# A change to a kernel

A Trainium2 kernel in Tile. Each change is traced through the code before it is run; then its result is given, and at the end why.

## The inputs

From the reference program:

~~~python
D_MODEL = 1024
BATCH = 1
SEQ = 512
DEPTH = 2
M_HEADS = 4
M_HEAD_DIM = 256
M_WIDTH = M_HEADS * M_HEAD_DIM
M_CHUNK = 128
CONV_WIDTH = 5
ATT_SLOTS = 8
ATT_HEAD_DIM = 64
ATT_PATTERNS = ((128, 1), (512, 4), (2048, 16))
N_PATTERNS = 3
ATT_HEADS = ATT_SLOTS * N_PATTERNS
ATT_WIDTH = ATT_HEADS * ATT_HEAD_DIM
ATT_OUT = ATT_SLOTS * ATT_HEAD_DIM
D_FF = -(-8 * D_MODEL // (3 * 256)) * 256
DN_ALPHA = (2 * DEPTH) ** 0.25
DN_BETA = (8 * DEPTH) ** -0.25
LN_EPS = 1e-5
NEG = -1e30
IN_SECTIONS = (2 * M_WIDTH, M_WIDTH, M_WIDTH, 4 * M_HEADS, 3 * ATT_WIDTH, 2 * D_MODEL)
N_IN = sum(IN_SECTIONS)
HEAD_DIM = 64
EPS = 1e-6
LRU_WIDTH = D_MODEL // 2
LRU_BLOCKS = 8
LRU_BLOCK = LRU_WIDTH // LRU_BLOCKS
LRU_CONV = 4
LRU_C = 8.0
SB_HEADS = 8
SB_WIDTH = SB_HEADS * HEAD_DIM
Q_BLOCK = 128
N_EVEN_SPLITS = 5
SWA_HEADS = D_MODEL // HEAD_DIM
SWA_KV_HEADS = 4
SWA_GROUP = SWA_HEADS // SWA_KV_HEADS
WINDOW = 128
D_FF_2 = 2816
FFN_CONV = 3
N_EVEN = (DEPTH + 1) // 2
def setup_inputs(seed=0):
    out = dict(first_inputs(seed))
    for name, value in second_inputs(seed + 1).items():
        if name != "x":
            out[name + "_2"] = value
    return out
def setup_inputs(seed=0):
    import zlib
    import numpy as np
    out = dict(_drawn_inputs(seed))
    spreads = {}
    factors = {'conv_w': 5.983,
     'conv_b': 64.0,
     'gn_w': 8.0,
     'b_ada': 5.513,
     'norm_mix_g_2': 8.0,
     'norm_ffn_g_2': 7.621,
     'ev_conv_b_2': 4.595,
     'ev_ba_2': 8.0,
     'ev_bx_2': 8.0,
     'ev_qn_g_2': 8.0,
     'ev_kn_g_2': 21.799,
     'od_qn_g_2': 24.319,
     'od_kn_g_2': 28.196,
     'od_sinks_2': 64.0,
     'ffn_conv_b_2': 8.0}
    for name, (base, spread) in spreads.items():
        noise = np.random.default_rng([zlib.crc32(name.encode()), seed]).standard_normal(out[name].shape)
        drawn = base * np.exp(spread * noise) if base else spread * noise
        out[name] = __import__('jax').numpy.asarray(drawn.astype(out[name].dtype))
    for name, factor in factors.items():
        out[name] = (out[name] * factor).astype(out[name].dtype)
    return out
~~~

## The kernel

This version passes the check below. Parts that the changes do not touch are left out, as marked.

~~~python
# ... lines 1 to 6 stand in the diff
from concourse import mybir
F32 = mybir.dt.float32
F32R = mybir.dt.float32r
AF = mybir.ActivationFunctionType
ALU = mybir.AluOpType
PSUM = bass.MemoryType.PSUM
P = 128
T = 512
D = 1024
KD = D // P
FF = 2816
KF = FF // P
DEPTH = 2
ALPHA = (2 * DEPTH) ** 0.25
LN_EPS = 1e-5
RMS_EPS = 1e-6
NBLK = 4176
CHUNK = 16
NCHUNK = NBLK // CHUNK
# ... lines 26 to 30 left out
HALVES = (slice(0, 256), slice(256, 512))
BIG = 1e30
QK0, V0, O0, GT0, AT0, BR0 = 0, 2048, 3072, 4096, 4112, 8720
def vec_layout():
    cols, at = {}, 0
    def put(name, n):
        nonlocal at
        cols[name] = at
        at += n
# ... lines 40 to 64 left out
VCOL, NVEC = vec_layout()
def vec_array(i):
    out = np.zeros((P, NVEC), np.float32)
    def put(name, v):
        v = np.asarray(v).reshape(-1, P).T
        out[:, VCOL[name]:VCOL[name] + v.shape[1]] = v
# ... lines 71 to 80 left out
        for sec, at in ((0, 0), (2, 32), (1, 64), (3, 96)):
# ... lines 82 to 102 left out
CST = {"sum": 0, "mean": 128, "ones": 256, "ident": 288, "bones": 416, "mf": 544, "mb": 672, "swa": 800, "strict": 1056}
# ... lines 104 to 108 left out
    def put(name, v, n=128, at=0):
        c[:, CST[name] + at:CST[name] + at + n] = v
# ... lines 111 to 176 left out
HP = (slice(0, 64), slice(64, 128))
class Mean:
    def __init__(self, m, pool, tag):
        self.m = m
        self.rows = pool.tile([P, T], F32, name=tag)
        self.last = {}
    def half(self, k, ap, hs):
        m, g = self.m, k % 4
        mm = m.nc.tensor.matmul(self.rows[32 * g:32 * g + 32, hs], m.cst("ones", 32), ap[:, hs], start=k < 4, stop=k >= 4,
                                tile_position=(0, 32 * g))
# ... lines 187 to 195 stand in the diff
class Total:
    def __init__(self, m):
        self.m = m
        self.acc = m.get()
        self.first = self.last = None
    def add(self, k, ap, hs):
        eng = self.m.nc.vector
        if k == 0:
            self.first = ap
        elif k < KD - 1:
            a = self.acc.f[:, hs]
            eng.tensor_tensor(out=a, in0=self.first[:, hs] if k == 1 else a, in1=ap[:, hs], op=ALU.add)
        else:
            self.last = ap
    def spread(self, tmp, hs):
        m, nc = self.m, self.m.nc
        b = m.pst.tile([P, T], F32, name="t")
        nc.tensor.matmul(b[:, hs], m.cst("mean"), self.acc.f[:, hs], start=True, stop=False)
        nc.tensor.matmul(b[:, hs], m.cst("mean"), self.last[:, hs], start=False, stop=True)
        return b
# ... lines 216 to 228 stand in the diff
    def term(self, k, hs, bias=0.0):
        m = self.m
        if self.kind == "ln":
            return self.r[k].f
        if k not in self.hold:
            self.hold[k] = m.get()
        sq = self.hold[k].f
        m.nc.scalar.activation(sq[:, hs], self.r[k].f[:, hs], AF.Square, bias=bias)
        return sq
# ... lines 238 to 243 left out
    def whole(self, k):
        self.start(True)
        self.sum.add(k, self.term(k, slice(0, T)), slice(0, T))
# ... lines 247 to 250 left out
        if k == KD - self.tails - 1:
            self.m.load_rsqrt(self.r[k].f[:, 0:1])
    def tail(self, k, hs):
        self.sum.add(k, self.term(k, hs), hs)
    def half(self, k, hs, bias=0.0):
        self.start(False)
        self.sum.half(k, self.term(k, hs, bias), hs)
        self.free(k)
    LEAD = {"ln": (11, 4), "rms": (5, 0)}
# ... lines 260 to 276 stand in the diff
            return
# ... lines 278 to 289 stand in the diff
    def out(self, k, hs):
        m, nc = self.m, self.m.nc
        sc, sh = self.cols[0][:, k:k + 1], self.cols[1][:, k:k + 1]
        us = m.get()
        t, h = us.f[:, hs], self.u[k].h
        nc.vector.scalar_tensor_tensor(out=t, in0=self.r[k].f[:, hs], scalar=sc, in1=self.y.f[:, hs], op0=ALU.mult, op1=ALU.mult)
        nc.scalar.activation(h.r[:, hs], t, AF.Identity, bias=sh, scale=1.0)
        nc.vector.scalar_tensor_tensor(out=self.u[k].l.r[:, hs], in0=t, scalar=sh, in1=h.f[:, hs],
                                       op0=ALU.add, op1=ALU.subtract)
        m.put(us)
    def residual(self, k):
        m, nc = self.m, self.m.nc
# ... lines 302 to 319 stand in the diff
class Chain:
    def __init__(self, m, r, last):
        self.m, self.r = m, r
        self.ln = Norm(m, r, "ln", None, (m.vec("ln2_g1", 0, 8), m.vec("ln2_b1", 0, 8)))
        self.rms = last["n"] = m.rms_norm(0, 0, r)
        self.out = self.rms.out
    def lead(self):
        return self.ln.lead()
    def set_tails(self, n):
        return self.ln.set_tails(n)
    def whole(self, k):
        self.ln.whole(k)
    def tail(self, k, hs):
        self.ln.tail(k, hs)
    def mean(self, hs):
        self.ln.mean(hs)
    def squares(self, hs, n):
        self.ln.squares(hs, n)
    def scale(self, hs):
        nc, (g, b) = self.m.nc, self.ln.res
        self.ln.scale(hs)
        for k in range(KD):
            t = self.r[k].f[:, hs]
            nc.vector.scalar_tensor_tensor(out=t, in0=t, scalar=g[:, k:k + 1], in1=self.ln.y.f[:, hs], op0=ALU.mult, op1=ALU.mult)
            self.rms.half(k, hs, b[:, k:k + 1])
            nc.scalar.activation(t, t, AF.Identity, bias=b[:, k:k + 1], scale=1.0)
        self.rms.scale(hs)
# ... lines 347 to 349 left out
    def done(self):
        self.ln.done()
        self.rms.done()
class Model:
    def __init__(self, ctx, tc, ins, out, dbg=None, stop=None):
        self.tc, self.nc, self.ins, self.out, self.dbg_out, self.stop = tc, tc.nc, ins, out, dbg, stop
        self.plan = []
        pool = lambda name, bufs, **kw: ctx.enter_context(tc.tile_pool(name=name, bufs=bufs, **kw))
        self.cp = pool("cp", 1)
        self.wtp = pool("wtp", 2)
        self.whp = pool("whp", 5)
        self.adp = pool("adp", 2)
        self.drp = pool("drp", 2, space=bass.MemoryType.DRAM)
        self.sm = pool("sm", 4)
        self.pacc = pool("pacc", 3, space=PSUM)
        self.pss = pool("pss", 2, space=PSUM)
        self.pst = pool("pst", 1, space=PSUM)
        self.pso = pool("pso", 2, space=PSUM)
        self.slots = pool("slots", 1)
        self.freeq = deque(range(NSLOT))
        self.peak = NSLOT
        self.late = []
        self.flip = 0
# ... lines 373 to 378 stand in the diff
        return Slot(i, self.slots.tile([P, T], F32R if rounded else F32, name=f"slot{i}", tag=f"slot{i}"), rounded)
    def put(self, *slots):
        for s in slots:
            if isinstance(s, HL):
                self.freeq.append(s.h.i)
                self.freeq.append(s.l.i)
            elif isinstance(s, (list, tuple)):
                self.put(*s)
            else:
                self.freeq.append(s.i)
    def hl(self):
        return HL(self.get(True), self.get(True))
    def small(self, n, tag, bufs=None):
        return self.sm.tile([P, n], F32, name=tag, tag=tag, **({} if bufs is None else {"bufs": bufs}))
    def dbg(self, name, aps):
        if self.dbg_out is not None and name in self.dbg_out:
            for k, ap in enumerate(aps):
# ... lines 396 to 415 stand in the diff
    def proj(self, name, l, c, xs, k0=0):
        nc = self.nc
        if (name, l, c) in self.ready:
            return self.ready.pop((name, l, c))
        acc = self.pacc.tile([P, T], F32, name="acc")
        n = len(xs)
        for k in range(n):
            wh, wl = self.block(name, l, k0 + k, c)
            nc.tensor.matmul(acc, wh, xs[k].h.r, start=k == 0, stop=False)
            nc.tensor.matmul(acc, wh, xs[k].l.r, start=False, stop=False)
            nc.tensor.matmul(acc, wl, xs[k].h.r, start=False, stop=k == n - 1)
        return acc
    def proj_tokens(self, name, l, c, xs):
        nc = self.nc
        ws = []
        for k in range(len(xs)):
            n = len(self.plan) % UNIT * P
            self.block(name, l, k, c)
            self.block(name, l, k, c + P)
            ws.append((self.wh[:, n:n + 2 * P], self.wl[:, n:n + 2 * P]))
        accs = []
        for a in range(2):
            accs.append(self.pacc.tile([P, T], F32, name="acc"))
            last = None
            for b in range(2):
                acc, jj = accs[a][:, 256 * b:256 * b + 256], slice((2 * a + b) * P, (2 * a + b + 1) * P)
                for k, (wh, wl) in enumerate(ws):
                    m = nc.tensor.matmul(acc, xs[k].h.r[:, jj], wh, start=k == 0, stop=False)
                    if k == 0:
                        self.behind(m, last)
# ... lines 446 to 452 stand in the diff
                for a in range(len(specs))]
# ... lines 454 to 460 stand in the diff
                if (a, k) not in blks:
                    blks[a, k] = self.block(*specs[a][:2], k0 + k, specs[a][2])
                (wh, wl), acc = blks[a, k], accs[a]
                m = nc.tensor.matmul(acc[:, hs], wh, xs[k].h.r[:, hs], start=k == 0, stop=False)
                if k == 0:
                    self.behind(m, last[a])
                nc.tensor.matmul(acc[:, hs], wh, xs[k].l.r[:, hs], start=False, stop=False)
                last[a] = nc.tensor.matmul(acc[:, hs], wl, xs[k].h.r[:, hs], start=False, stop=k == n - 1)
                yield hs, a, k == n - 1, acc
    def fetch(self, specs):
        self.fetched = [(sp, [self.block(*sp[:2], k, sp[2]) for k in range(KD)]) for sp in specs]
    def begin(self, xs):
        accs = [self.pacc.tile([P, T], F32, name="acc") if a < 3 else self.pso.tile([P, T], F32, name="o")
                for a in range(len(self.fetched))]
        for k in range(KD):
            for acc, (sp, blks) in zip(accs, self.fetched):
                wh, wl = blks[k]
                self.nc.tensor.matmul(acc, wh, xs[k].h.r, start=k == 0, stop=False)
                self.nc.tensor.matmul(acc, wh, xs[k].l.r, start=False, stop=False)
                self.nc.tensor.matmul(acc, wl, xs[k].h.r, start=False, stop=k == KD - 1)
                self.ready[sp] = acc
    def behind(self, later, earlier):
        if earlier is not None:
# ... lines 484 to 489 stand in the diff
        return copy
    def vec(self, name, k=0, n=1):
        a = VCOL[name] + k
        return self.vecs[:, a:a + n]
    def cst(self, name, n=128):
        a = CST[name]
        return self.sums[:, a:a + n] if a < CST["ident"] else self.consts[:, a - CST["ident"]:a - CST["ident"] + n]
    def evac(self, out, in_):
        self.flip ^= 1
        if self.flip:
            self.nc.scalar.copy(out, in_)
        else:
# ... lines 502 to 517 stand in the diff
        nc.gpsimd.memset(self.eps[:, 1:2], RMS_EPS)
        zero = self.cp.tile([P, 1], F32, name="zero")
        nc.gpsimd.memset(zero, 0.0)
        self.zero = zero.to_broadcast([P, T])
# ... lines 522 to 537 stand in the diff
                nc.vector.tensor_scalar(out=v, in0=v, scalar1=0.5, scalar2=None, op0=ALU.mult)
        for name in ("eba", "ebx"):
            v = self.vec(name, 0, 4)
            nc.vector.tensor_scalar(out=v, in0=v, scalar1=0.5, scalar2=None, op0=ALU.mult)
        for name in ("eqg", "okg"):
            v = self.vec(name)
# ... lines 544 to 549 stand in the diff
        for blk in range(2):
            for l in range(DEPTH):
                self.adac[blk, l] = self.cp.tile([P, 48], F32, name=f"ada{blk}{l}")
        self.vn = [self.cp.tile([P, 4, 258], F32R, name=f"vn{k}") for k in range(2)]
        for k in range(2):
            col = self.small(4, "vcol")
# ... lines 556 to 561 stand in the diff
        bias = f"b_ada{l}" if blk == 0 else f"ada_b{l}"
        ad = self.adac[blk, l]
        for g in groups:
            accs = []
            for n in range(4):
                acc = self.get()
                for q in range(4):
                    wt = self.adp.tile([P, 2, T], F32, name="wada")
                    nc.sync.dma_start(out=wt, in_=w[4 * g + n, q])
                    for j in range(2):
                        k = 2 * q + j
                        c = self.csil[:, 8 * blk + k:8 * blk + k + 1]
                        if k == 0:
                            nc.vector.tensor_scalar(out=acc.f, in0=wt[:, j, :], scalar1=c, scalar2=None, op0=ALU.mult)
                        else:
                            nc.vector.scalar_tensor_tensor(out=acc.f, in0=wt[:, j, :], scalar=c, in1=acc.f,
                                                           op0=ALU.mult, op1=ALU.add)
                accs.append(acc)
                if n < 3:
                    yield
            rows = self.pss.tile([P, T], F32, name="s")
            for n, acc in enumerate(accs):
                nc.tensor.matmul(rows[32 * n:32 * n + 32, :], self.cst("ones", 32), acc.f, start=True, stop=True,
                                 tile_position=(0, 32 * n))
            self.put(accs)
            rs = self.get()
            yield
            nc.scalar.copy(rs.f, rows)
            cols = self.pst.tile([P, T], F32, name="t")
            for c in range(4):
                nc.tensor.transpose(cols[:, c * P:(c + 1) * P], rs.f[:, c * P:(c + 1) * P], self.ident)
            c0 = 16 * g
            nc.vector.tensor_tensor(out=ad[:, c0:c0 + 16].rearrange("p (n c) -> p n c", n=4),
                                    in0=cols.rearrange("p (c n e) -> p n c e", c=4, n=4)[:, :, :, 0],
                                    in1=self.vec(bias, c0, 16).rearrange("p (n c) -> p n c", n=4), op=ALU.add)
            sc = ad[:, 8:16] if g == 0 else ad[:, 32:40]
            if g != 1:
                nc.vector.tensor_scalar(out=sc, in0=sc, scalar1=1.0, scalar2=None, op0=ALU.add)
            if blk == 0 and g != 0:
                gt = ad[:, 16:24] if g == 1 else ad[:, 40:48]
# ... lines 602 to 613 stand in the diff
                nc.tensor.matmul(rows[32 * g:32 * g + 32, 0:256], self.csil[:, k:k + 1].to_broadcast([P, 32]),
                                 wt.f[:, 256 * j:256 * j + 256], start=k < 4, stop=k >= 4, tile_position=(0, 32 * g))
# ... lines 616 to 621 stand in the diff
        by = lambda ap: ap.rearrange("p (n f) -> p f n", n=2)[:, f]
        nc.vector.tensor_tensor(out=by(self.adac[0, 0][:, 0:16]), in0=t[:, 0:2], in1=by(self.vec("b_ada0", 0, 16)), op=ALU.add)
        self.put(rs)
    def background(self, n=1):
        for _ in range(n):
            while self.jobs:
                try:
                    next(self.jobs[0])
                    break
                except StopIteration:
                    self.jobs.popleft()
# ... lines 633 to 635 left out
    def rstd(self, var, eps, y, a, hs, with_ln=False):
        nc = self.nc
        col = self.eps[:, 0:1] if eps == LN_EPS else self.eps[:, 1:2]
        y, a, var = y.f[:, hs], a.f[:, hs], var[:, hs]
        if with_ln:
            self.behind(nc.scalar.activation(a, var, AF.Ln, bias=col, scale=1.0), self.table)
            nc.scalar.activation(y, a, AF.Exp, scale=-0.5)
        else:
            self.last_rsqrt = nc.scalar.activation(y, var, AF.Abs_reciprocal_sqrt, bias=col, scale=1.0)
# ... lines 645 to 647 left out
    def load_rsqrt(self, dep):
        t = self.small(1, "arsd")
        return self.nc.scalar.activation(t, dep, AF.Abs_reciprocal_sqrt, bias=1.0, scale=0.0)
    def conv(self, acc, out, taps, bias):
        nc = self.nc
        centre = [w for d, w in taps if d == 0][0]
        nc.scalar.activation(out, acc, AF.Identity, bias=bias, scale=centre)
# ... lines 655 to 660 left out
    def mlstm_gates(self, l, u):
        nc = self.nc
        acc = self.proj("w_in", l, "gates", u)
        bg = self.vec(f"bg{l}")
        it, ft, tmp, b = self.get(), self.get(), self.get(), self.get()
# ... lines 666 to 669 left out
        nc.scalar.activation(tmp.f[h64], tmp.f[h64], AF.Exp, scale=-1.0)
        nc.scalar.activation(tmp.f[h64], tmp.f[h64], AF.Ln, bias=1.0)
# ... lines 672 to 690 left out
        for src, dst in ((c, ccol), (m, ecol)):
# ... lines 692 to 700 left out
    def mlstm_head(self, l, hd, u, gates):
        nc = self.nc
        dr, ccol, ecol = gates
        rows = [self.get(), self.get()]
# ... lines 705 to 707 left out
        for m in (2 * hd, 2 * hd + 1, 8 + 2 * hd, 8 + 2 * hd + 1):
            acc = self.proj("w_in", l, QK0 + m * P, u)
            y, th = self.get(), self.get()
# ... lines 711 to 720 left out
        for a, acc in enumerate(self.proj_tokens("w_in", l, V0 + 2 * hd * P, u)):
# ... lines 722 to 734 left out
        for j in range(4):
# ... lines 736 to 742 left out
            for d in range(2):
                plain, diag = nb[d]
# ... lines 745 to 787 left out
        rs = self.small(4, "rs")
        nc.gpsimd.tensor_tensor(out=rs, in0=ve, in1=self.mhalf, op=ALU.pow)
        og = []
        for n in range(2):
            acc = self.proj("w_in", l, O0 + (2 * hd + n) * P, u)
            th = self.get()
# ... lines 794 to 803 left out
        res = []
# ... lines 805 to 815 left out
    def attention_pair(self, l, sp, u):
# ... lines 817 to 820 left out
        acc = self.proj("w_in", l, base, u)
        q0 = [self.query(acc, x, 0.125) for x in range(2)]
        acc = self.proj("w_in", l, base + 1536, u)
        k0 = [self.keys(acc, x, False) for x in range(2)]
        acc = self.proj("w_in", l, base + 3072, u)
# ... lines 826 to 847 left out
        for x in range(2):
            c1 = AT0 + 512 + sp * P + 64 * x
# ... lines 850 to 857 left out
            src = acc.rearrange("p (i b a) -> p a b i", a=4, b=4)
# ... lines 859 to 876 left out
        cols = lambda ap, x, i: ap.rearrange("p (x y i) -> p x y i", x=2, y=2)[:, x, :, i]
# ... lines 878 to 947 left out
        nc.tensor.transpose(t[0:16, 0:P], ls, self.ident)
# ... lines 949 to 953 left out
        for y, dst in enumerate((l0, w)):
# ... lines 955 to 959 left out
        nc.vector.tensor_tensor(out=nt(d.f), in0=nr(w.f), in1=nt(l0.f), op=ALU.subtract)
        nc.scalar.activation(d.f, d.f, AF.Tanh, scale=0.5)
        nc.gpsimd.tensor_tensor(out=w.f, in0=o12s.f, in1=o0s.f, op=ALU.subtract)
        nc.vector.scalar_tensor_tensor(out=w.f, in0=d.f, scalar=1.0, in1=w.f, op0=ALU.add, op1=ALU.mult)
        nc.vector.scalar_tensor_tensor(out=o0s.f, in0=w.f, scalar=0.5, in1=o0s.f, op0=ALU.mult, op1=ALU.add)
        self.put(l0, w, d, o12s)
        return o0s
# ... lines 967 to 972 stand in the diff
            self.residuals(3)
        self.dbg(f"hm{l}", [s.f for s in hm])
        ob = [self.attention_pair(l, sp, u) for sp in range(4)]
        self.dbg(f"ob{l}", [s.f for s in ob])
        hmp = []
        for s in hm:
            pr = self.hl()
            self.split(s.f, pr)
            self.put(s)
            hmp.append(pr)
        ya = []
        for m in range(8):
            if m >= 2:
                self.background()
            acc = self.proj("w_in", l, BR0 + m * P, u)
            th = self.get()
            nc.scalar.activation(th.f, acc, AF.Tanh, scale=0.5)
            acc = self.proj("w_a", l, m * P, hmp)
            nc.vector.scalar_tensor_tensor(out=th.f, in0=th.f, scalar=1.0, in1=acc, op0=ALU.add, op1=ALU.mult)
            ya.append(th)
# ... lines 993 to 1000 left out
        for m in range(8):
            self.background()
            acc = self.proj("w_in", l, BR0 + D + m * P, u)
            th = self.get()
# ... lines 1005 to 1015 left out
    def add_proj(self, name, l, xs, g, r, k0=0, norm=None, following=()):
# ... lines 1017 to 1032 left out
        def go(products, count):
            for _ in range(count):
                hs, a, done, acc = next(products)
# ... lines 1036 to 1040 left out
        def sums(products, hs):
            c0, c1 = norm.lead()
# ... lines 1043 to 1048 left out
        first, second = HALVES
# ... lines 1050 to 1059 left out
        ahead = self.proj_halves(following, norm.u, by_input=True)
# ... lines 1061 to 1068 left out
        self.later = self.later[n:]
    def ffn_first(self, l, u, g, r, norm, following):
        nc = self.nc
        for half in range(2):
            gs = []
            for f in range(11 * half, 11 * half + 11):
# ... lines 1075 to 1078 left out
                th, s = self.get(), self.get()
                nc.scalar.activation(th.f, a1, AF.Tanh, scale=0.5)
                nc.vector.scalar_tensor_tensor(out=s.f, in0=th.f, scalar=1.0, in1=a1, op0=ALU.add, op1=ALU.mult)
                nc.vector.tensor_tensor(out=s.f, in0=s.f, in1=a3, op=ALU.mult)
                pr = self.hl()
                self.split(s.f, pr)
                self.put(th, s)
                gs.append(pr)
                if f >= 3:
                    self.residuals(1)
            if half:
                self.put(u)
                self.finish_jobs()
            self.add_proj("w2", l, gs, g, r, 11 * half, norm=norm() if half else None, following=following)
    def first_block(self):
# ... lines 1094 to 1122 stand in the diff
            cols, res = self.ln_cols(f"{which}_g{l}", f"{which}_b{l}", sc, sh, ALPHA)
            last["n"] = Norm(self, r, "ln", cols, res)
            return last["n"]
        for l in range(DEPTH):
            u = norm.u
            self.dbg(f"u{l}", [s.h.f for s in u])
            mg = self.mixer(l, u)
            norm = ln_norm(l, "ln1", A(l, 4), A(l, 3))
            self.add_proj("w_out", l, mg, A(l, 2), r, norm=norm, following=[
                ("w1", l, 0), ("w3", l, 0), ("w1", l, P), ("w3", l, P), ("w1", l, 2 * P)])
            self.dbg(f"r{l}", [s.f for s in r])
            self.jobs.append(self.ada(*((0, 1) if l == 0 else (1, 0)), range(3)))
            if l == 0:
                self.ffn_first(l, norm.u, A(l, 5), r, lambda: ln_norm(0, "ln2", A(1, 1), A(1, 0)),
                               [("w_in", 1, c) for c in ("gates", QK0, QK0 + P)])
                norm = last["n"]
            else:
# ... lines 1140 to 1145 stand in the diff
        C = lambda k: cc[:, 8 * k:8 * k + 8]
        g, b = self.vec(g, 0, 8), self.vec(b, 0, 8)
        nc.vector.tensor_tensor(out=C(0), in0=g, in1=sc1, op=ALU.mult)
        nc.vector.tensor_tensor(out=C(1), in0=b, in1=sc1, op=ALU.mult)
        nc.vector.tensor_tensor(out=C(1), in0=C(1), in1=sh, op=ALU.add)
# ... lines 1151 to 1153 left out
    def rms_norm(self, l, which, x):
        ad = self.adac[1, l]
        cc = self.small(8, "cols2", 2)
        self.nc.vector.tensor_tensor(out=cc, in0=ad[:, 8 + 24 * which:16 + 24 * which],
                                     in1=self.vec(("nmix", "nffn")[which] + str(l), 0, 8), op=ALU.mult)
        return Norm(self, x, "rms", (cc, ad[:, 24 * which:24 * which + 8]))
    def head_norm(self, acc, gain):
        nc = self.nc
        raw, sq, y = self.get(), self.get(), self.get()
        nc.scalar.copy(raw.f, acc)
        nc.scalar.activation(sq.f, acc, AF.Square)
        var = self.pss.tile([P, T], F32, name="s")
        nc.tensor.matmul(var, self.cst("bones"), sq.f, start=True, stop=True)
        self.rstd(var, RMS_EPS, y, sq, slice(0, T), with_ln=True)
# ... lines 1168 to 1176 left out
    def queries(self, acc, gain):
        nc, sq = self.nc, self.get()
        nc.scalar.activation(sq.f, acc, AF.Square)
        var = self.pst.tile([P, T], F32, name="t")
# ... lines 1181 to 1185 left out
        self.rstd(var, RMS_EPS, SmallF(rq), SmallF(t), slice(0, 8), with_ln=True)
        self.put(sq)
        return qa, rq
    def keys(self, src, x, pool=True):
# ... lines 1190 to 1211 left out
        for acc in self.proj_tokens(name, l, c, u):
# ... lines 1213 to 1215 left out
    def lru(self, m, y, n2sp):
        nc = self.nc
        ths = []
        for n, (w, b) in enumerate((("wa", "eba"), ("wx", "ebx"))):
            bd = self.get()
            nc.scalar.dma_start(out=bd.f[:, 0:P], in_=self.ins[w][m])
            z = self.pss.tile([P, T], F32, name="s")
            nc.tensor.matmul(z, bd.f[:, 0:P], y.f, start=True, stop=True)
            th = self.get()
            nc.scalar.activation(th.f, z, AF.Tanh, bias=self.vec(b, m), scale=0.5)
            self.put(bd)
            ths.append(th)
        tau, b = ths
        c, c2 = n2sp[:, m:m + 1], self.n4sp[:, m:m + 1]
        a, w = self.get(), self.get()
        nc.scalar.activation(a.f, tau.f, AF.Exp, bias=c2, scale=c2)
        nc.scalar.activation(tau.f, tau.f, AF.Tanh, bias=c, scale=c)
        nc.vector.scalar_tensor_tensor(out=w.f, in0=a.f, scalar=1.0, in1=tau.f, op0=ALU.add, op1=ALU.mult)
        nc.vector.scalar_tensor_tensor(out=w.f, in0=a.f, scalar=-1.0, in1=w.f, op0=ALU.add, op1=ALU.subtract)
# ... lines 1235 to 1237 left out
        self.put(w)
        return a, tau, b
    def softplus_cols(self):
        nc = self.nc
# ... lines 1242 to 1248 stand in the diff
        nc.vector.tensor_tensor(out=y2, in0=y, in1=y, op=ALU.mult)
        n = 10
        nc.vector.tensor_scalar(out=s, in0=y2, scalar1=1.0 / (2 * n + 1), scalar2=1.0 / (2 * n - 1),
                                op0=ALU.mult, op1=ALU.add)
        for k in range(n - 2, -1, -1):
            nc.vector.tensor_tensor(out=s, in0=s, in1=y2, op=ALU.mult)
            nc.vector.tensor_scalar(out=s, in0=s, scalar1=1.0 / (2 * k + 1), scalar2=None, op0=ALU.add)
        nc.vector.tensor_tensor(out=s, in0=s, in1=y, op=ALU.mult)
        nc.vector.tensor_scalar(out=t, in0=lam, scalar1=2.0, scalar2=0.0, op0=ALU.mult, op1=ALU.min)
        nc.vector.scalar_tensor_tensor(out=s, in0=s, scalar=-4.0, in1=t, op0=ALU.mult, op1=ALU.add)
        return s
    def ln_exp_table(self, after):
        self.table = self.nc.scalar.preload_act_table_set("natural_log_exp_and_others")
        self.behind(self.table, after)
    def stick_weights(self, qa, ka, rq, i):
        nc = self.nc
        n = (i + 1) * P
        ii = slice(i * P, n)
        zp = self.pss.tile([P, T], F32, name="s")
# ... lines 1268 to 1270 left out
        nc.tensor.matmul(zp[:, w - 256:w], self.ident_r, self.strict.r[:, a:a + 256], start=False, stop=True)
        zs, es, ss = self.get(), self.get(), self.get()
        z, e, sp = (v.f[:, 0:n] for v in (zs, es, ss))
        nc.scalar.activation(z, zp[:, 0:n], AF.Copy, scale=rq)
        nc.scalar.activation(e, zp[:, 0:n], AF.Abs, scale=rq)
        nc.scalar.activation(e, e, AF.Exp, scale=-1.0)
        nc.scalar.activation(e, e, AF.Ln, bias=1.0)
# ... lines 1278 to 1299 left out
    def mix_even(self, u):
        nc = self.nc
        W = lambda c: self.proj("ev_w_in_2", 0, c, u)
# ... lines 1303 to 1318 left out
        for m in range(4):
            a, om, ix, g = lr[m]
            sq = nc.scalar.activation(om.f, om.f, AF.Sqrt, scale=-0.25)
# ... lines 1322 to 1335 left out
        def heads(pr):
            qa = self.queries(W(1024 + pr * P), self.vec("eqg"))
            ks = self.head_norm(W(1536 + pr * P), self.vec("ekg"))
# ... lines 1339 to 1363 left out
    def swa_weights(self, qa, k, rq, nsinks, i):
# ... lines 1365 to 1367 left out
        by = lambda ap: ap.rearrange("p (x w) -> p x w", x=2)
# ... lines 1369 to 1371 left out
        sc = self.small(2, "swa_sc", 4)
# ... lines 1373 to 1396 left out
    def mix_odd(self, u):
        nc = self.nc
        W = lambda c: self.proj("od_w_in_2", 0, c, u)
        self.ln_exp_table(self.last_rsqrt)
        ks = []
# ... lines 1402 to 1434 left out
    def ffn_second(self, l, u, g, r, norm):
        nc = self.nc
        for half in range(2):
            gs = []
            for f in range(11 * half, 11 * half + 11):
# ... lines 1440 to 1442 left out
                y, th = self.get(), self.get()
# ... lines 1444 to 1457 left out
    def second_block(self, x, norm):
        nc = self.nc
        last = {}
# ... lines 1461 to 1463 left out
        for l in range(DEPTH):
# ... lines 1465 to 1467 left out
            norm = self.rms_norm(l, 1, x)
# ... lines 1469 to 1474 left out
            norm = last["n"]
# ... lines 1476 to 1485 left out
_SHAPES = {
# ... lines 1487 to 1509 left out
def kernel(**inputs):
# ... lines 1511 to 1513 left out
    ins = {n: nc.dram_tensor(f"in_{n}_dram", s, F32, kind="ExternalInput").ap() for n, s in _SHAPES.items()}
# ... lines 1515 to 1522 left out
~~~

## The check

Each version is built for the chip and then run in the instruction-level simulator with its race detector on. The run must end, and the outputs must be finite and agree with the reference within bounds. A version can fail by a data race, a semaphore race, a deadlock, NaN or inf, wrong values, a read of memory that it has not written, or a refusal by the build. The simulator fills memory that was never written with NaN and refuses most reads of bytes that still belong to an earlier tile. Tile gives a tile its slot at its first write; tiles of one tag take their slots in the order in which the code first writes them, while other ready work may be reordered; a deadlock over slots is found when the kernel is built.

## Change 1, to the kernel above

~~~diff
--- before.py
+++ after.py
@@ -1,6 +1,6 @@
 import math
 from collections import deque
-from contextlib import ExitStack
+from contextlib import ExitStack, contextmanager
 import numpy as np
 import concourse.bass as bass
 import concourse.tile as tile
@@ -187,9 +187,12 @@
         if k < 4:
             m.behind(mm, self.last.get(g))
         self.last[g] = mm
-    def spread(self, tmp, hs):
+    def collect(self, tmp, hs):
+        self.m.nc.scalar.copy(tmp.f[:, hs], self.rows[:, hs])
+    def spread(self, tmp, hs, collected=False):
         m, nc = self.m, self.m.nc
-        nc.scalar.copy(tmp.f[:, hs], self.rows[:, hs])
+        if not collected:
+            self.collect(tmp, hs)
         b = m.pst.tile([P, T], F32, name="t")
         nc.tensor.matmul(b[:, hs], m.cst("sum"), tmp.f[:, hs], start=True, stop=True)
         return b
@@ -216,13 +219,13 @@
 class Norm:
     def __init__(self, m, r, kind, cols, res=None):
         self.m, self.r, self.kind, self.cols, self.res = m, r, kind, cols, res
-        self.sum = None
+        self.sum = self.sq = None
         self.tmp = None
         self.hold = {}
         self.tails = NTAIL
-    def start(self, total):
+    def start(self, total, bank=None):
         if self.sum is None:
-            self.sum = Total(self.m) if total else Mean(self.m, self.m.pso, "o")
+            self.sum = Total(self.m) if total else bank or Mean(self.m, self.m.pso, "o")
             self.tmp, self.y, self.a = self.m.get(), self.m.get(), self.m.get()
             if total:
                 self.hold["acc"] = self.sum.acc
@@ -260,17 +263,22 @@
     def lead(self):
         return self.LEAD[self.kind]
     def mean(self, hs):
+        if self.kind == "ln":
+            self.means(hs, self.sum.spread(self.tmp, hs))
+            self.centre(hs, range(KD))
+    def means(self, hs, mu):
+        m = self.m
+        if self.sq is None:
+            self.sq = Mean(m, m.pss, "s")
+        m.nc.scalar.copy(self.y.f[:, hs], mu[:, hs])
+        self.sqs = {}
+    def centre(self, hs, ks):
         m, nc, r = self.m, self.m.nc, self.r
-        if self.kind != "ln":
-            return
-        if hs.start == 0:
-            self.sq = Mean(m, m.pss, "s")
-        mu = self.sum.spread(self.tmp, hs)
-        nc.scalar.copy(self.y.f[:, hs], mu[:, hs])
-        for k in range(KD):
+        for k in ks:
             nc.vector.tensor_tensor(out=r[k].f[:, hs], in0=r[k].f[:, hs], in1=self.y.f[:, hs], op=ALU.subtract)
-        self.sqs = [m.get() for _ in range(KD)]
-        for k in range(KD):
+        for k in ks:
+            self.sqs[k] = m.get()
+        for k in ks:
             nc.scalar.activation(self.sqs[k].f[:, hs], r[k].f[:, hs], AF.Square)
     def squares(self, hs, n):
         if self.kind != "ln":
@@ -278,12 +286,12 @@
         for k in range(4 * n, 4 * n + 4):
             self.sq.half(k, self.sqs[k].f, hs)
             self.m.put(self.sqs[k])
-    def scale(self, hs):
+    def scale(self, hs, collected=False):
         m = self.m
         if hs.start == 0:
             self.u = [m.hl() for _ in range(KD)] if self.cols is not None else []
         if self.kind == "ln":
-            var, eps = self.sq.spread(self.a, hs), LN_EPS
+            var, eps = self.sq.spread(self.a, hs, collected), LN_EPS
         else:
             var, eps = self.sum.spread(self.tmp, hs), RMS_EPS
         m.rstd(var, eps, self.y, self.a, hs)
@@ -302,18 +310,9 @@
         (g, b), r = self.res, self.r[k].f
         nc.vector.scalar_tensor_tensor(out=r, in0=r, scalar=g[:, k:k + 1], in1=self.y.f, op0=ALU.mult, op1=ALU.mult)
         nc.scalar.activation(r, r, AF.Identity, bias=b[:, k:k + 1], scale=1.0)
-    def plain(self, hs):
-        self.mean(hs)
-        self.squares(hs, 0)
-        self.squares(hs, 1)
-        self.scale(hs)
-        for k in range(KD):
-            eng = self.m.nc.gpsimd if k in (2, 5, 7) else self.m.nc.vector
-            eng.tensor_tensor(out=self.r[k].f[:, hs], in0=self.r[k].f[:, hs], in1=self.y.f[:, hs], op=ALU.mult)
-        self.done()
     def done(self):
         m = self.m
-        if self.kind == "ln" and self.cols is not None:
+        if self.res is not None and self.cols is not None:
             m.later += [lambda k=k: self.residual(k) for k in range(KD)]
         m.put(self.tmp, self.a, list(self.hold.values()), m.late)
         m.late = [self.y]
@@ -373,6 +372,7 @@
         self.ready = {}
         self.jobs = deque()
         self.later = []
+        self.wt_next = None
     def get(self, rounded=False):
         i = self.freeq.popleft()
         self.peak = min(self.peak, len(self.freeq))
@@ -396,20 +396,22 @@
                 self.nc.sync.dma_start(out=self.dbg_out[name][k], in_=ap)
         if self.stop == name:
             raise StopIteration
+    def chunk(self, n):
+        self.wt_next = self.wtp.tile([P, CHUNK * P], F32, name="wt")
+        self.nc.sync.dma_start(out=self.wt_next, in_=self.ins["ws"][n].rearrange("p a b -> p (a b)"))
     def block(self, name, l, k, c):
         nc = self.nc
         n = len(self.plan)
         self.plan.append((name, l, k, c))
         if n % CHUNK == 0:
-            self.wt = self.wtp.tile([P, CHUNK * P], F32, name="wt")
-            nc.sync.dma_start(out=self.wt, in_=self.ins["ws"][n // CHUNK].rearrange("p a b -> p (a b)"))
+            if self.wt_next is None:
+                self.chunk(n // CHUNK)
+            self.wt, self.wt_next = self.wt_next, None
         if n % UNIT == 0:
             self.wh = self.whp.tile([P, UNIT * P], F32R, name="wh")
             self.wl = self.whp.tile([P, UNIT * P], F32R, name="wl")
             src = self.wt[:, (n % CHUNK) * P:(n % CHUNK + UNIT) * P]
-            copy = nc.scalar.copy(self.wh, src)
-            if n == 0:
-                self.behind(copy, self.last_rsqrt)
+            nc.scalar.copy(self.wh, src)
             nc.vector.tensor_tensor(out=self.wl, in0=src, in1=self.wh, op=ALU.subtract)
         s = slice((n % UNIT) * P, (n % UNIT + 1) * P)
         return self.wh[:, s], self.wl[:, s]
@@ -446,7 +448,7 @@
                     nc.tensor.matmul(acc, xs[k].l.r[:, jj], wh, start=False, stop=False)
                     last = nc.tensor.matmul(acc, xs[k].h.r[:, jj], wl, start=False, stop=k == len(xs) - 1)
         return accs
-    def proj_halves(self, specs, xs, k0=0, by_input=False):
+    def proj_halves(self, specs, xs, k0=0, by_input=False, blks=None):
         nc = self.nc
         n = len(xs)
         accs = [self.pacc.tile([P, T], F32, name="acc") if a < 3 else self.pso.tile([P, T], F32, name="o")
@@ -454,7 +456,7 @@
         order = [(a, k) for a in range(len(specs)) for k in range(n)]
         if by_input:
             order.sort(key=lambda ak: ak[1])
-        blks = {}
+        blks = {} if blks is None else blks
         last = [None] * len(specs)
         for hs in HALVES:
             for a, k in order:
@@ -484,6 +486,18 @@
             self.tc.add_manual_dep(later.ins, earlier.ins.name,
                                    mybir.DependencyInfo(mybir.DependencyClass.NoSync, mybir.DependencyReason.DATA),
                                    reason="accumulation groups of one bank")
+    @contextmanager
+    def in_order(self):
+        traced = self.nc.cur_bb.bb.instructions
+        n = len(traced)
+        yield
+        last = {}
+        for i in list(traced[n:]):
+            if i.engine in (mybir.EngineType.PE, mybir.EngineType.DVE, mybir.EngineType.Activation):
+                if i.engine in last:
+                    self.tc.add_manual_dep(i, last[i.engine].name, mybir.DependencyInfo(
+                        mybir.DependencyClass.NoSync, mybir.DependencyReason.DATA), reason="order of the text")
+                last[i.engine] = i
     def split(self, src, pair):
         copy = self.nc.scalar.copy(pair.h.r, src)
         self.nc.vector.tensor_tensor(out=pair.l.r, in0=src, in1=pair.h.f, op=ALU.subtract)
@@ -502,16 +516,21 @@
             self.nc.vector.tensor_copy(out, in_)
     def setup(self):
         nc = self.nc
-        self.vecs = self.cp.tile([P, NVEC], F32, name="vecs")
-        nc.sync.dma_start(out=self.vecs, in_=self.ins["vecs"])
+        cols = self.cp.tile([P, 16], F32, name="c_cols")
+        nc.sync.dma_start(out=cols, in_=self.ins["vecs"][:, VCOL["c1"]:VCOL["c1"] + 16])
         n = CST["ident"]
         self.sums = self.cp.tile([P, n], F32, name="sums")
         nc.scalar.dma_start(out=self.sums, in_=self.ins["cst"][:, 0:n])
         self.x = [self.get() for _ in range(KD)]
-        for k in range(KD):
-            (nc.sync if k % 2 else nc.scalar).dma_start(out=self.x[k].f, in_=self.ins["xT"][k])
+        for hs in HALVES:
+            for k in range(KD):
+                (nc.sync if k % 2 or hs.start else nc.scalar).dma_start(out=self.x[k].f[:, hs], in_=self.ins["xT"][k][:, hs])
+            if hs.start == 0:
+                self.vecs = self.cp.tile([P, NVEC], F32, name="vecs")
+                nc.sync.dma_start(out=self.vecs, in_=self.ins["vecs"])
+                self.chunk(0)
+                self.adas = deque([self.ada_load(0)])
         self.consts = self.cp.tile([P, NCST - n], F32, name="consts")
-        nc.scalar.dma_start(out=self.consts, in_=self.ins["cst"][:, n:])
         self.ident = self.cst("ident")
         self.eps = self.cp.tile([P, 2], F32, name="eps")
         nc.gpsimd.memset(self.eps[:, 0:1], LN_EPS)
@@ -522,16 +541,15 @@
         self.mhalf = self.cp.tile([P, 4], F32, name="mhalf")
         nc.gpsimd.memset(self.mhalf, -0.5)
         self.ident_r = self.cp.tile([P, 128], F32R, name="ident_r")
-        nc.vector.tensor_copy(self.ident_r, self.ident)
         self.csil = self.cp.tile([P, 16], F32, name="csil")
-        c = self.vec("c1", 0, 16)
+        self.n4sp = self.cp.tile([P, 4], F32, name="n4sp")
         th = self.small(16, "th_c")
-        nc.scalar.activation(th, c, AF.Tanh, scale=0.5)
+        nc.scalar.activation(th, cols, AF.Tanh, scale=0.5)
         nc.vector.tensor_scalar(out=th, in0=th, scalar1=0.5, scalar2=0.5, op0=ALU.mult, op1=ALU.add)
-        nc.vector.tensor_mul(self.csil, th, c)
-        self.n2sp = self.softplus_cols()
-        self.n4sp = self.cp.tile([P, 4], F32, name="n4sp")
-        nc.vector.tensor_scalar(out=self.n4sp, in0=self.n2sp, scalar1=2.0, scalar2=None, op0=ALU.mult)
+        nc.vector.tensor_mul(self.csil, th, cols)
+        self.setup_tiles()
+    def setup_columns(self):
+        nc = self.nc
         for l in range(DEPTH):
             for name, n in ((f"conv_w{l}_0", 96), (f"gn_w{l}", 8), (f"fcw{l}_0", 4 * KF)):
                 v = self.vec(name, 0, n)
@@ -544,6 +562,8 @@
             nc.vector.tensor_scalar(out=v, in0=v, scalar1=0.125, scalar2=None, op0=ALU.mult)
         v = self.vec("b_ada0", 8, 8)
         nc.vector.tensor_scalar(out=v, in0=v, scalar1=1.0, scalar2=None, op0=ALU.add)
+    def setup_tiles(self):
+        nc = self.nc
         self.dup = self.cp.tile([P, 1], F32, name="dup")
         nc.gpsimd.memset(self.dup, 1.0 / 32)
         self.adac = {}
@@ -556,6 +576,10 @@
             nc.gpsimd.memset(col, (1 - k) / 16.0)
             for j in (256, 257):
                 nc.vector.tensor_copy(self.vn[k][:, :, j], col)
+    def setup_late(self):
+        nc = self.nc
+        nc.sync.dma_start(out=self.consts, in_=self.ins["cst"][:, CST["ident"]:])
+        nc.vector.tensor_copy(self.ident_r, self.ident)
     def ada(self, blk, l, groups):
         nc = self.nc
         w = self.ins["ada1" if blk == 0 else "ada2"][l]
@@ -602,12 +626,15 @@
                 nc.vector.tensor_scalar(out=gt, in0=gt, scalar1=0.5, scalar2=None, op0=ALU.mult)
             self.put(rs)
             yield
-    def ada_tile(self, f):
+    def ada_load(self, f):
+        ws = [self.get() for _ in range(4)]
+        for q, wt in enumerate(ws):
+            self.nc.sync.dma_start(out=wt.f, in_=self.ins["ada0"][f, q])
+        return ws
+    def ada_sums(self):
         nc = self.nc
         rows = self.pss.tile([P, T], F32, name="s")
-        for q in range(4):
-            wt = self.get()
-            nc.sync.dma_start(out=wt.f, in_=self.ins["ada0"][f, q])
+        for q, wt in enumerate(self.adas.popleft()):
             for j in range(2):
                 k = 2 * q + j
                 g = k % 4
@@ -616,6 +643,9 @@
             self.put(wt)
         rs = self.get()
         nc.scalar.copy(rs.f[:, 0:256], rows[:, 0:256])
+        return rs
+    def ada_columns(self, f, rs):
+        nc = self.nc
         t = self.pst.tile([P, T], F32, name="t")
         for j in range(2):
             nc.tensor.matmul(t[:, j:j + 1], rs.f[:, P * j:P * j + P], self.dup, start=True, stop=True)
@@ -967,6 +997,9 @@
     def mixer(self, l, u):
         nc = self.nc
         gates = self.mlstm_gates(l, u)
+        if l == 0:
+            self.n2sp = self.softplus_cols()
+            nc.vector.tensor_scalar(out=self.n4sp, in0=self.n2sp, scalar1=2.0, scalar2=None, op0=ALU.mult)
         hm = []
         for hd in range(4):
             hm += self.mlstm_head(l, hd, u, gates)
@@ -1094,29 +1127,9 @@
         nc = self.nc
         r = self.x
         A = lambda l, k: self.adac[0, l][:, 8 * k:8 * k + 8]
-        norm = Norm(self, r, "ln", None)
-        for k in range(KD):
-            norm.half(k, slice(0, T))
-        self.behind(self.load_rsqrt(r[5].f[:, 0:1]), self.sp_exp)
-        norm.plain(slice(0, T))
-        specs = [("w_in", 0, c) for c in ("gates", 0, P, 8 * P, 9 * P)]
-        accs = [(self.pacc if n < 3 else self.pso).tile([P, T], F32, name="acc" if n < 3 else "o") for n in range(5)]
-        norm.u = [self.hl() for _ in range(KD)]
-        for k in range(KD):
-            self.ada_tile(k)
-            sc, sh = A(0, 1)[:, k:k + 1], A(0, 0)[:, k:k + 1]
-            u, t = norm.u[k], self.get()
-            nc.scalar.activation(u.h.r, r[k].f, AF.Identity, bias=sh, scale=sc)
-            nc.vector.tensor_scalar(out=t.f, in0=r[k].f, scalar1=sc, scalar2=sh, op0=ALU.mult, op1=ALU.add)
-            nc.vector.tensor_tensor(out=u.l.r, in0=t.f, in1=u.h.f, op=ALU.subtract)
-            self.put(t)
-            nc.gpsimd.tensor_scalar(out=r[k].f, in0=r[k].f, scalar1=ALPHA, scalar2=0.0, op0=ALU.mult, op1=ALU.add)
-            for sp, acc in zip(specs, accs):
-                wh, wl = self.block(*sp[:2], k, sp[2])
-                nc.tensor.matmul(acc, wh, u.h.r, start=k == 0, stop=False)
-                nc.tensor.matmul(acc, wh, u.l.r, start=False, stop=False)
-                nc.tensor.matmul(acc, wl, u.h.r, start=False, stop=k == KD - 1)
-        self.ready.update(zip(specs, accs))
+        with self.in_order():
+            norm = self.first_norm(r, A(0, 1), A(0, 0))
+        self.setup_late()
         self.jobs.append(self.ada(0, 0, [1, 2]))
         last = {}
         def ln_norm(l, which, sc, sh):
@@ -1140,6 +1153,71 @@
                 self.ffn_first(l, norm.u, A(l, 5), r, lambda: Chain(self, r, last),
                                [("ev_w_in_2", 0, m * P) for m in range(4)])
         return r, last["n"]
+    def first_norm(self, r, sc, sh):
+        nc = self.nc
+        first, second = HALVES
+        specs = [("w_in", 0, c) for c in ("gates", 0, P, 8 * P, 9 * P)]
+        blks = {}
+        def weights(k):
+            for a, sp in enumerate(specs):
+                if k < KD:
+                    blks[a, k] = self.block(*sp[:2], k, sp[2])
+        norm = Norm(self, r, "ln", (sc, sh))
+        self.load_rsqrt(self.eps[:, 0:1])
+        norm.sq = Mean(self, self.pss, "s")
+        norm.start(False, norm.sq)
+        for k in range(KD):
+            norm.half(k, first)
+        self.setup_columns()
+        norm.mean(first)
+        weights(0)
+        norm.squares(first, 0)
+        norm.squares(first, 1)
+        norm.scale(first)
+        self.adas.append(self.ada_load(1))
+        self.ada_columns(0, self.ada_sums())
+        norm.out(0, first)
+        ahead = self.proj_halves(specs, norm.u, by_input=True, blks=blks)
+        def products():
+            for a, sp in enumerate(specs):
+                _, _, done, acc = next(ahead)
+                if done:
+                    self.ready[sp] = acc
+        def other(k):
+            if k == 1:
+                for j in range(KD):
+                    norm.half(j, second)
+                norm.sum.collect(norm.tmp, second)
+            elif k == 2:
+                norm.means(second, norm.sum.spread(norm.tmp, second, True))
+            elif k in (3, 4):
+                norm.centre(second, range(4 * k - 12, 4 * k - 8))
+            elif k == 5:
+                norm.squares(second, 0)
+                norm.squares(second, 1)
+                norm.sq.collect(norm.a, second)
+            elif k == 6:
+                norm.scale(second, True)
+        for k in range(KD):
+            if k + 2 < KD:
+                self.adas.append(self.ada_load(k + 2))
+            rs = self.ada_sums() if k + 1 < KD else None
+            weights(k + 1)
+            products()
+            if rs is not None:
+                self.ada_columns(k + 1, rs)
+                norm.out(k + 1, first)
+            other(k)
+        norm.out(0, second)
+        for k in range(KD):
+            if k + 1 < KD:
+                norm.out(k + 1, second)
+            products()
+        norm.done()
+        def residual(k):
+            nc.vector.scalar_tensor_tensor(out=r[k].f, in0=r[k].f, scalar=ALPHA, in1=norm.y.f, op0=ALU.mult, op1=ALU.mult)
+        self.later += [lambda k=k: residual(k) for k in range(KD)]
+        return norm
     def ln_cols(self, g, b, sc1, sh, alpha):
         nc = self.nc
         cc = self.small(32, "cols", 2)
@@ -1242,7 +1320,7 @@
         lam = self.vec("elam", 0, 4)
         t, e, y, y2, s = (self.cp.tile([P, 4], F32, name=f"sp{k}") for k in range(5))
         nc.scalar.activation(t, lam, AF.Abs)
-        self.sp_exp = nc.scalar.activation(e, t, AF.Exp, scale=-1.0)
+        nc.scalar.activation(e, t, AF.Exp, scale=-1.0)
         nc.vector.tensor_scalar(out=y, in0=e, scalar1=2.0, scalar2=None, op0=ALU.add)
         nc.vector.reciprocal(y, y)
         nc.vector.tensor_tensor(out=y, in0=y, in1=e, op=ALU.mult)
~~~

### Trace

1. Hunks in order.
- Import: `contextmanager` added.
- `Mean`: `collect` split out of `spread`, with a `collected` flag; touches `rows` and `tmp`.
- `Norm`: `sq` starts as None; `start` takes a `bank`; `mean` splits into `means` and `centre`; `sqs` becomes a dict; `plain` is removed; the condition in `done` changes.
- `Model`: `wt_next`, `chunk`; `block` loses the edge behind `last_rsqrt`.
- `proj_halves`: caller may pass `blks`.
- `in_order`: NoSync edges on PE, DVE and Activation.
- `setup`: a new `c_cols` tile, `xT` loaded by halves, early `chunk(0)` and `ada_load(0)`, later `consts` and softplus, with `setup_columns`, `setup_tiles` and `setup_late` split off.
- `ada_tile`: split into `ada_load`, `ada_sums` and `ada_columns`.
- `mixer`: softplus when `l == 0`.
- `first_block`: calls `first_norm`, pipelined over two column halves.
- `softplus_cols`: `sp_exp` dropped.

2. Does each moved name have a writer before its first reader? `csil` now comes from `cols`, the same 16 columns at `VCOL["c1"]`, loaded by their own DMA. `vecs` is loaded in `setup`, and `setup_columns` runs in `first_norm` before `ada_columns(0, ...)`, so `b_ada0[8:16]` has its +1 before it is added. `dup` and `adac` come from `setup_tiles`, called at the end of `setup`. `eps` is memset before `load_rsqrt(self.eps[:, 0:1])`.

3. `consts` is the largest move. `self.ident` is formed before the DMA, but forming a view reads nothing. In `first_norm` the constants used are `ones` (256..287) and `sum` (0..127). `cst` takes both from `sums`, because `a < CST["ident"]`. `ada_columns` uses `dup`, not `ident`. `setup_late` is written before the mixer and before the job using `transpose(..., self.ident)`. `ident_r` is copied after that DMA. No early read here.

4. Are `n2sp` and `n4sp` ready for `lru`? `mixer(0)` writes both, and the second block follows. `n4sp` is allocated in `setup` and the five `sp{k}` tiles at the later call. The removed `sp_exp` was read only by the removed line in `first_block`. `last_rsqrt` is still set by `rstd`.

5. Sum and sum of squares now share one bank: `norm.sq = Mean(self, self.pss, "s")` and `norm.start(False, norm.sq)`. Could a `start` destroy a live sum? For columns 0:256, k=0..3 start quadrants 0..3 and k=4..7 finish them. `norm.mean(first)` copies them to `tmp`. The squares then write the same columns, a WAR that Tile orders behind the copy, and `m.behind(mm, self.last.get(g))` puts each start behind that quadrant's previous matmul. `scale(first)` collects into `a`. At `other(1)` columns 256:512 go through the same quadrants and are collected; at `other(5)` the squares follow. The Trainium skill's PSUM page says a first matmul clears bits, not data, over bank × quadrant. Each quadrant has only one group open at a time, so no partial sum is lost. Every copy covers 128 rows written in four 32-row groups.

6. PSUM rotation. `pss` has two banks: the shared `Mean` holds one until `other(5)`, and successive `ada_sums` rows take the other, freed by the `rs` copy. `pst` has one: each `spread` result is read by `means` or `rstd` before the next `ada_columns` in the text. `proj_halves` takes three `pacc` and two `pso`, and the new norm leaves `pso` free. With PE, DVE and ACT all held to text order, is there a cycle? Every release needed by a new tile comes from an earlier line, so these banks give none.

7. Weight blocks. `weights(0)` fills blocks 0..4 and `weights(k+1)` at trip k fills the next five, ending at 39, in the same k-major, spec-minor order as the removed loop. `chunk(0)` is consumed at n=0 and `wt_next` becomes None; n=16 and n=32 load chunks 1 and 2. All 40 blocks now stay live into the second half. The value of `UNIT` is left out, but `add_proj` already holds five following specs × 8 inputs through `proj_halves`, also 40 blocks, within the same five buffers per tag. Starting at n=0 is the most aligned case, so the requirement is no greater.

8. Generator count. `products` calls `next(ahead)` five times. There are 8 trips in each of two loops: 80 calls, matching 2 halves × 8 inputs × 5 specs. `ready` is set at k=7 of the first half and again in the second, before any consumer. The last call still lands on a yield, so no StopIteration.

9. Data for each trip. Before the loop `out(0, first)` follows `ada_columns(0)`. Trip 0: queue holds load 1; load 2 is appended; load 1 is summed; input 0 is multiplied; column 1 and `out(1, first)` follow. Trip 3: load 5 appended, load 4 summed, `out(4, first)`, then `centre(second, 0..3)`. Trip 6: load 7 summed, `out(7, first)`, `scale(second, True)`. Trip 7: input 7 multiplied. In the second loop `out(0, second)` precedes product 0 and `out(k+1)` precedes product k+1. `u[k]` is never read ahead of its half.

10. Does `means(second, ...)` overwrite something the first half still needs? It writes `y[:, 256:512]`, while `out(k, first)` reads `y[:, 0:256]`. `sqs = {}` comes after the first squares were consumed and returned. `tmp` second was collected at trip 1 and is used at trip 2; `a` second is collected at trip 5 and used at trip 6. `hs.start == 0` allocates `u` only once.

11. Slots at the peak, near trip 4: 8 for x, 3 for `tmp,y,a`, 16 for u, 8 ada buffers and 4 squares, then 4 more squares after one ada load is returned; at trip 5, 8 + 3 + 16 + 8 + 8 = 43, plus one or two temporaries. `NSLOT` is left out. `ffn_first` holds r 8, u 16 and 11 pairs (22), that is 46, plus `y`, `th`, `s`, so the new peak stays below demand already met. `c_cols` adds 64 bytes per partition; the total cannot be formed.

12. Arithmetic. Before: `r=(x-mu)*y`, `u=r*sc+sh`, then `r*=ALPHA`. Now `out` forms `r*sc*y + sh` from centred r, and `residual` applies ALPHA and y later. `done` adds no ordinary residual since `res` is None; eight closures are appended. `mixer` calls `residuals(3)` in each of four heads, 12 places for 8, before `w_out` adds into r. `y` stays in `m.late` until the next norm's `done`. Other ln norms keep both `res` and `cols`, and the Chain's ln has no `cols`, so their behaviour is unchanged.

13. `in_order`: does a NoSync edge stand in for a needed semaphore? `add_manual_dep` adds an ordering edge; the tracked read-after-write dependencies are recorded separately at each instruction. The same call with the same arguments is already used by `behind`. `nc.cur_bb.bb.instructions` is not shown elsewhere; nothing printed makes it invalid. No scalar DMA is issued inside the block.

14. Legality: halves are 256 columns inside one bank; new DMAs go DRAM to SBUF; the residual is a DVE op on SBUF with an immediate and two tensors at partition 0. The Trainium skill's rule on VectorE inputs starting in different quadrants is not touched.

15. No fault followed through. The riskiest new access is the shared bank, closed by the copy before each reuse and by `self.last.get(g)` ordering each start. The remaining doubt is the new builder use in `in_order` and the small space growth. The forecast is a pass.

Verdict before the run: it passes the check (chance of passing: 82 in 100).

### Result

The version passed the check. It also gave the right result on a Trainium2 chip.

## Why change 1 passed

A near version deadlocked:

~~~text
DeadlockException: Deadlock detected!
Tile o_301 (needed by I-314, InstMatmult from kernel.py::466) is waiting for a slot of tag 'o' (without tag= or offset=, a tile's tag is its name) of pool 'pso' (bufs=2); all of that tag's slots are held by o_160, o_300.
Tile slot48_539 (needed by I-543, InstDMACopy from kernel.py::632) is waiting for a slot of tag 'slot48' (without tag= or offset=, a tile's tag is its name) of pool 'slots' (bufs=1); all of that tag's slots are held by slot48_277.
[cut]
~~~

From that version to this one:

~~~diff
--- before.py
+++ after.py
@@ -220,11 +220,11 @@
     def __init__(self, m, r, kind, cols, res=None):
         self.m, self.r, self.kind, self.cols, self.res = m, r, kind, cols, res
-        self.sum = None
+        self.sum = self.sq = None
         self.tmp = None
         self.hold = {}
         self.tails = NTAIL
-    def start(self, total):
+    def start(self, total, bank=None):
         if self.sum is None:
-            self.sum = Total(self.m) if total else Mean(self.m, self.m.pso, "o")
+            self.sum = Total(self.m) if total else bank or Mean(self.m, self.m.pso, "o")
             self.tmp, self.y, self.a = self.m.get(), self.m.get(), self.m.get()
             if total:
@@ -269,5 +269,5 @@
     def means(self, hs, mu):
         m = self.m
-        if hs.start == 0:
+        if self.sq is None:
             self.sq = Mean(m, m.pss, "s")
         m.nc.scalar.copy(self.y.f[:, hs], mu[:, hs])
@@ -1165,4 +1165,6 @@
         norm = Norm(self, r, "ln", (sc, sh))
         self.load_rsqrt(self.eps[:, 0:1])
+        norm.sq = Mean(self, self.pss, "s")
+        norm.start(False, norm.sq)
         for k in range(KD):
             norm.half(k, first)
~~~

The place most likely to break is the two-bank `pso` pool. `proj_halves` takes tiles "o" for its fourth and fifth accumulators, and both stay in use through the second half.

The near version let `start(False)` build the sums on `Mean(self.m, self.m.pso, "o")`. That bank is still needed at `other(1)`, where `norm.half(j, second)` and `collect` come after the trip-0 products. Its message fits: `o_301`, needed by a matmul, waits while `o_160` and `o_300` hold both slots. Likely `o_160` is the sums and `o_300` the fourth accumulator. `in_order` keeps the second-half sums behind the waiting matmul on PE, so the bank cannot be freed. The `slot48` line is likely a consequence, since work stopped.

The passing lines are `norm.sq = Mean(self, self.pss, "s")` and `norm.start(False, norm.sq)`. Sums and squares share one `pss` bank, the other serves `ada_sums`, and both `o` slots stay free. `if self.sq is None` stops `means` from building a second bank.

Reuse is sound because each group is copied to `tmp` or `a` before the next start in its quadrant. The skill's PSUM page says a first matmul clears bits, not data. The slot rule comes from the message and the pool's `bufs`.

The trace in hindsight. The forecast was right. Step 6 decided it: "the new norm leaves `pso` free" is what the near version lacked, and step 5 shows that sharing the bank loses no sum. Step 15 ranks the reuse of that bank above the slot count, though the near run failed on slots.

Step 11, "plus one or two temporaries", is false at the 43 peak: `ada_sums` returns four buffers before it takes `rs`, so a temporary makes 39 + 1 = 40, and the peak stays 43.

Step 7 rested on the left-out `UNIT`, step 11 on `NSLOT`, and step 13 on unprinted builder behaviour. Step 13's "same arguments" is not exact: the `reason` string differs from the one in `behind`. The pass settles these for this build: slots, weight buffers and `in_order` sufficed. The chip run also gave the right result.

To carry over. When a change overlaps two halves and pins each engine to text order, list every PSUM tile still needed by a later line and check that each tag's `bufs` covers them together with the accumulators first written in between.
